# Semaphore thresholds for the triangle masks in the per-head stick-breaking loop

A Trainium2 kernel in raw Bass, reviewed for correctness before it was run.

## The reference

~~~python
import math
import jax, jax.numpy as jnp
from jax import lax
import numpy as np
D_MODEL = 2048
BATCH = 1
SEQ = 512
DEPTH = 1
CHUNK = 64
D_MIX = D_MODEL
SB_HEADS = 8
SB_HEAD_DIM = 128
D_SB = SB_HEADS * SB_HEAD_DIM
POOL_WINDOWS = (2, 4, 8, 16)
POOL_GROUPS = len(POOL_WINDOWS)
D_POOL = D_MIX - D_SB
POOL_GROUP = D_POOL // POOL_GROUPS
D_IN = 4 * D_SB + 2 * D_POOL
Q_BLOCK = 128
EPS = 1e-6
kernel_name = "hybrid_stickbreak_pool_block"
def _rmsnorm(x, gain):
    x32 = x.astype(jnp.float32)
    y = x32 * lax.rsqrt(jnp.mean(x32 * x32, axis=-1, keepdims=True) + EPS)
    return (y * gain.astype(jnp.float32)).astype(x.dtype)
def _stick_breaking(q, k, v):
    b, h, s, dh = q.shape
    nb = s // Q_BLOCK
    scale = 1.0 / math.sqrt(dh)
    k_pos = jnp.arange(s, dtype=jnp.int32)
    q_blocks = q.reshape(b, h, nb, Q_BLOCK, dh).transpose(2, 0, 1, 3, 4)
    starts = jnp.arange(nb, dtype=jnp.int32) * Q_BLOCK
    def block(args):
        q_blk, start = args
        q_pos = start + jnp.arange(Q_BLOCK, dtype=jnp.int32)
        z = jnp.einsum('bhqd,bhkd->bhqk', q_blk, k,
                       preferred_element_type=jnp.float32) * scale
        mask = k_pos[None, :] < q_pos[:, None]
        log_keep = jnp.where(mask, jax.nn.log_sigmoid(-z), 0.0)
        log_after = lax.cumsum(log_keep, axis=3, reverse=True) - log_keep
        a = jnp.where(mask, jnp.exp(jax.nn.log_sigmoid(z) + log_after), 0.0)
        return jnp.einsum('bhqk,bhkd->bhqd', a.astype(v.dtype), v)
    out = lax.map(block, (q_blocks, starts))
    return out.transpose(1, 2, 0, 3, 4).reshape(b, h, s, dh)
def _multiscale_pool(u, w_pool, pool_scale):
    b, s, _ = u.shape
    u32 = u.astype(jnp.float32)
    c = jnp.cumsum(u32, axis=1)
    t = jnp.arange(s, dtype=jnp.int32)
    outs = []
    for g, w in enumerate(POOL_WINDOWS):
        sl = slice(g * POOL_GROUP, (g + 1) * POOL_GROUP)
        cg = c[:, :, sl]
        lag = jnp.pad(cg[:, :s - w], ((0, 0), (w, 0), (0, 0)))
        count = jnp.minimum(t + 1, w).astype(jnp.float32)[None, :, None]
        mixed = (cg - lag) / count - u32[:, :, sl]
        outs.append(jnp.einsum('bsc,cd->bsd', mixed, w_pool[g].astype(jnp.float32)))
    y = jnp.concatenate(outs, axis=-1) * pool_scale.astype(jnp.float32)
    return y.astype(u.dtype)
def setup_inputs(seed: int = 0) -> dict:
    key = jax.random.key(seed)
    ks = jax.random.split(key, 8)
    x = jax.random.normal(ks[0], (BATCH, SEQ, D_MODEL), jnp.float32)
    pre_norm_gain = 1.0 + 0.05 * jax.random.normal(ks[1], (DEPTH, D_MODEL), jnp.float32)
    w_in = jax.random.normal(ks[2], (DEPTH, D_MODEL, D_IN), jnp.float32) * D_MODEL ** -0.5
    w_pool = jax.random.normal(ks[3], (DEPTH, POOL_GROUPS, POOL_GROUP, POOL_GROUP), jnp.float32) * POOL_GROUP ** -0.5
    pool_scale = 1.0 + 0.1 * jax.random.normal(ks[4], (DEPTH, D_POOL), jnp.float32)
    w_out = jax.random.normal(ks[5], (DEPTH, D_MIX, D_MODEL), jnp.float32) * D_MIX ** -0.5
    post_norm_gain = 1.0 + 0.05 * jax.random.normal(ks[6], (DEPTH, D_MODEL), jnp.float32)
    return {"x": x, "pre_norm_gain": pre_norm_gain, "w_in": w_in, "w_pool": w_pool,
            "pool_scale": pool_scale, "w_out": w_out, "post_norm_gain": post_norm_gain}
def reference(x, pre_norm_gain, w_in, w_pool, pool_scale, w_out, post_norm_gain):
    b, s, _ = x.shape
    split_at = [D_SB, 2 * D_SB, 3 * D_SB, 4 * D_SB, 4 * D_SB + D_POOL]
    h = x
    for layer in range(DEPTH):
        hn = _rmsnorm(h, pre_norm_gain[layer])
        proj = jnp.einsum('bsd,de->bse', hn, w_in[layer])
        q, k, v, g_a, u_b, g_b = jnp.split(proj, split_at, axis=-1)
        def heads(t):
            return t.reshape(b, s, SB_HEADS, SB_HEAD_DIM).transpose(0, 2, 1, 3)
        y_a = _stick_breaking(heads(q), heads(k), heads(v))
        y_a = y_a.transpose(0, 2, 1, 3).reshape(b, s, D_SB) * jax.nn.silu(g_a)
        y_b = _multiscale_pool(u_b, w_pool[layer], pool_scale[layer]) * jax.nn.silu(g_b)
        mix = jnp.concatenate([y_a, y_b], axis=-1)
        out = jnp.einsum('bse,ed->bsd', mix, w_out[layer])
        h = h + _rmsnorm(out, post_norm_gain[layer])
    return h
_drawn_inputs = setup_inputs
def setup_inputs(seed=0):
    import zlib
    import numpy as np
    out = dict(_drawn_inputs(seed))
    spreads = {}
    factors = {}
    for name, (base, spread) in spreads.items():
        noise = np.random.default_rng([zlib.crc32(name.encode()), seed]).standard_normal(out[name].shape)
        drawn = base * np.exp(spread * noise) if base else spread * noise
        out[name] = __import__('jax').numpy.asarray(drawn.astype(out[name].dtype))
    for name, factor in factors.items():
        out[name] = (out[name] * factor).astype(out[name].dtype)
    return out
~~~

## The kernel before

This version failed with a data race:

~~~text
RaceCondition: Single-core race (core 0)
READ(tri) without proper synchronization with prior op WRITE(tri) which is Pool instruction #16, but this READ is only synchronized with Pool instructions through #15.
Prior Instruction I-1191 :  PL TensorScalarAffineSelect out=[dt.float32@tri_set+896:[[1280, 128], [1, 256]]] in=[R[Pool_zero], dt.float32@tri_set+896:[[1280, 128], [1, 256]]] base=0 pattern=[[0, 2], [1, 128]] channel_multiplier=-1 compare_op=AluOpType.is_gt fill_value=nan  update:S[softplus_masked]++1
Current Instruction I-386 : ACT Activation wait:S[softplus_masked]>=R[Activation_tmp_368] out=[dt.float32r@tri_hi_set:[[1280, 128], [1, 1280]]] in=[dt.float32@tri_set:[[1280, 128], [1, 1280]], 0, 1, 0] func=ActivationFunctionType.Copy  update:S[softplus_hi]++1
~~~

~~~python
from contextlib import ExitStack
import concourse.bass as bass
from concourse import mybir
F32 = mybir.dt.float32
F32R = mybir.dt.float32r
ACT = mybir.ActivationFunctionType
ALU = mybir.AluOpType
AX_X = mybir.AxisListType.X
P = 128
BANK = 512
SEQ = 512
D = 2048
KT = D // P
HEADS = 8
HD = 128
D_SB = HEADS * HD
GROUPS = 4
WINDOWS = (2, 4, 8, 16)
MAX_WINDOW = WINDOWS[-1]
TT = SEQ // P
CHUNK = 2048
KC = CHUNK // BANK
KK = KT // KC
V_CHUNKS = (D_SB // BANK) * KK
PER_HEAD = 5
HEAD_CHUNKS = PER_HEAD * HEADS
OUT_CHUNKS = (D // BANK) * KK
SCALE = float(HD) ** -0.5
EPS = 1e-6
WIDTH = [SEQ - P * b for b in range(TT)]
START = [0, BANK, 2 * BANK, BANK + WIDTH[1]]
TRI_COLS = sum(WIDTH)
def hybrid_layer(nc, xT, x, pre_gain, w_v, w_heads, w_pool, pool_scale, w_out, post_gain, out):
    with ExitStack() as ctx:
        def sb(name, shape, dt=F32, scope=ctx):
            return scope.enter_context(nc.sbuf_tensor(name, shape, dt))
        def sem(name):
            return ctx.enter_context(nc.semaphore(name))
        act_hi = sb("act_hi", [P, KT * SEQ], F32R)
        act_lo = sb("act_lo", [P, KT * SEQ], F32R)
        w_hi = [sb(f"w_hi{i}", [P, CHUNK], F32R) for i in range(2)]
        w_lo = [sb(f"w_lo{i}", [P, CHUNK], F32R) for i in range(2)]
        w_raw = [sb(f"w_raw{i}", [P, CHUNK]) for i in range(2)]
        mix = sb("mix", [P, KT * SEQ])
        post_gain_rows = sb("post_gain_rows", [P, D])
        rstd_rows = sb("rstd_rows", [P, SEQ])
        rstd_col = sb("rstd_col", [P, TT])
        ms_col = sb("ms_col", [P, TT])
        neg_half = sb("neg_half", [P, 1])
        ones_col = sb("ones_col", [P, 1])
        pre_gain_col = sb("pre_gain_col", [P, KT])
        pool_scale_col = sb("pool_scale_col", [P, 2 * GROUPS])
        count_fix = sb("count_fix", [P, GROUPS * MAX_WINDOW])
        inv_window = sb("inv_window", [P, GROUPS])
        positions = sb("positions", [P, MAX_WINDOW])
        out_ss = sb("out_ss", [P, TT * 4])
        out_ms = sb("out_ms", [P, TT])
        out_rstd = sb("out_rstd", [P, TT])
        neg_tri = sb("neg_tri", [P, P], F32R)
        neg_ones = sb("neg_ones", [P, P], F32R)
        heads_scope = ExitStack()
        v_rows = sb("v_rows", [P, TT * D_SB], scope=heads_scope)
        q_hi = sb("q_hi", [P, SEQ], F32R, heads_scope)
        q_lo = sb("q_lo", [P, SEQ], F32R, heads_scope)
        k_hi = sb("k_hi", [P, SEQ], F32R, heads_scope)
        k_lo = sb("k_lo", [P, SEQ], F32R, heads_scope)
        tri_hi = sb("tri_hi", [P, TRI_COLS], F32R, heads_scope)
        tri_lo = sb("tri_lo", [P, TRI_COLS], F32R, heads_scope)
        tri = sb("tri", [P, TRI_COLS], scope=heads_scope)
        drained = sb("drained", [P, SEQ], scope=heads_scope)
        work = sb("work", [P, SEQ], scope=heads_scope)
        cumsum = sb("cumsum", [P, MAX_WINDOW + SEQ], scope=heads_scope)
        mixed_hi = sb("mixed_hi", [P, SEQ], F32R, heads_scope)
        mixed_lo = sb("mixed_lo", [P, SEQ], F32R, heads_scope)
        wp_raw = sb("wp_raw", [P, 2 * P], scope=heads_scope)
        heads_scope.close()
        w_hi += [sb(f"w_hi{i}", [P, CHUNK], F32R) for i in (2, 3)]
        w_lo += [sb(f"w_lo{i}", [P, CHUNK], F32R) for i in (2, 3)]
        square = [tri[:, 0:SEQ], tri[:, SEQ:2 * SEQ]]
        ss_part = work
        eye = drained[:, 0:P]
        rstd_diag = cumsum[:, 0:SEQ]
        ones_sq = v_rows[:, TT * D_SB - P:]
        fill = tri[:, 2 * SEQ:2 * SEQ + P]
        ps = ctx.enter_context(nc.psum_tensor("ps", [P, 8 * BANK], F32))
        def bank(i):
            return ps[:, i * BANK:(i + 1) * BANK]
        ROWS = 0
        scores = ps[:, 0:TRI_COLS]
        Y = 3
        ACC = 4
        POOL = 6
        ms_ps = ps[:, POOL * BANK:POOL * BANK + TT]
        rstd_ps = bank(POOL + 1)
        small_loaded = sem("small_loaded")
        rows_gain_loaded = sem("rows_gain_loaded")
        X_PIECES = [(0, 2), (2, 4), (4, 8), (8, 12), (12, 16)]
        x_loaded = [sem(f"x_loaded{i}") for i in range(len(X_PIECES))]
        raw_loaded = [sem(f"raw_loaded{i}") for i in range(2)]
        wp_loaded = sem("wp_loaded")
        out_stored = sem("out_stored")
        w_hi_done = sem("w_hi_done")
        w_split = sem("w_split")
        chunk_done = sem("chunk_done")
        x_hi_done = sem("x_hi_done")
        x_split = sem("x_split")
        squared = sem("squared")
        ss_added = sem("ss_added")
        pool_const = sem("pool_const")
        pool_woken = sem("pool_woken")
        vec_const = sem("vec_const")
        eye_ready = sem("eye_ready")
        ms_summed = sem("ms_summed")
        ms_ready = sem("ms_ready")
        rstd_ready = sem("rstd_ready")
        diag_ready = sem("diag_ready")
        rstd_spread = sem("rstd_spread")
        qk_scaled = sem("qk_scaled")
        qk_hi_done = sem("qk_hi_done")
        qk_ready = sem("qk_ready")
        scores_done = sem("scores_done")
        z_abs = sem("z_abs")
        z_exp = sem("z_exp")
        z_ln = sem("z_ln")
        softplus_done = sem("softplus_done")
        softplus_masked = sem("softplus_masked")
        softplus_hi = sem("softplus_hi")
        softplus_ready = sem("softplus_ready")
        v_hi_done = sem("v_hi_done")
        v_ready = sem("v_ready")
        wp_hi_done = sem("wp_hi_done")
        wp_ready = sem("wp_ready")
        logits_done = sem("logits_done")
        weights_exp = sem("weights_exp")
        weights_masked = sem("weights_masked")
        weights_hi = sem("weights_hi")
        weights_ready = sem("weights_ready")
        y_done = sem("y_done")
        y_free = sem("y_free")
        gate_drained = sem("gate_drained")
        gate_abs = sem("gate_abs")
        gate_exp = sem("gate_exp")
        gate_ln = sem("gate_ln")
        gate_logsig = sem("gate_logsig")
        gate_sig = sem("gate_sig")
        gate_done = sem("gate_done")
        u_drained = sem("u_drained")
        u_summed = sem("u_summed")
        u_window = sem("u_window")
        u_fixed = sem("u_fixed")
        u_mixed = sem("u_mixed")
        mixed_hi_done = sem("mixed_hi_done")
        mixed_ready = sem("mixed_ready")
        pool_done = sem("pool_done")
        pool_free = sem("pool_free")
        mix_hi_done = sem("mix_hi_done")
        mix_split = sem("mix_split")
        rows_done = sem("rows_done")
        rows_free = sem("rows_free")
        rows_squared = sem("rows_squared")
        out_summed = sem("out_summed")
        out_ms_ready = sem("out_ms_ready")
        out_rstd_ready = sem("out_rstd_ready")
        final_done = sem("final_done")
        POOL_CONSTS = 4
        H0 = V_CHUNKS
        O0 = V_CHUNKS + HEAD_CHUNKS
        N_CHUNKS = O0 + OUT_CHUNKS
        def act_tile(t, k):
            return t[:, k * SEQ:(k + 1) * SEQ]
        block = ctx.enter_context(nc.Block())
        @block.sync
        def _(sp):
            for n in range(V_CHUNKS):
                if n >= 2:
                    sp.wait_ge(w_split, n - 1)
                sp.dma_start(w_raw[n % 2][:, :], w_v[n]).then_inc(raw_loaded[n % 2], 16)
                if n == 0:
                    sp.dma_start(pool_scale_col[:, :], pool_scale).then_inc(small_loaded, 16)
                if n == 3:
                    sp.dma_start(post_gain_rows[:, :],
                                 post_gain.partition_broadcast(P)).then_inc(rows_gain_loaded, 16)
            with sp.Fori(0, HEADS // 2) as i:
                for j in range(2):
                    for m in range(PER_HEAD):
                        at = PER_HEAD * j + m
                        n = H0 + 2 * PER_HEAD * i + at
                        sp.wait_ge(w_split, n - 1)
                        sp.dma_start(w_raw[at % 2][:, :],
                                     w_heads[2 * PER_HEAD * i + at]).then_inc(raw_loaded[at % 2], 16)
                        if m == 1:
                            sp.wait_ge(wp_ready, 2 * i + j)
                            sp.dma_start(wp_raw[:, :], w_pool[2 * i + j]).then_inc(wp_loaded, 16)
            with sp.Fori(0, OUT_CHUNKS // 4) as dc:
                for kk in range(4):
                    sp.wait_ge(w_split, O0 + 4 * dc + kk - 1)
                    sp.dma_start(w_raw[kk % 2][:, :], w_out[4 * dc + kk]).then_inc(raw_loaded[kk % 2], 16)
            for s in range(2):
                sp.wait_ge(w_split, N_CHUNKS - 1 + s)
                sp.dma_start(w_raw[s][:, :], x[s]).then_inc(raw_loaded[s], 16)
            for s in range(TT):
                for half in range(2):
                    sp.wait_ge(final_done, 2 * s + half + 1)
                    a = half * D // 2
                    sp.dma_start(out[s][:, a:a + D // 2],
                                 mix[:, s * D + a:s * D + a + D // 2]).then_inc(out_stored, 16)
                if s + 2 < TT:
                    sp.dma_start(w_raw[s % 2][:, :], x[s + 2]).then_inc(raw_loaded[s % 2], 16)
            sp.wait_ge(out_stored, 16 * 2 * TT)
        @block.scalar
        def _(act):
            act.dma_start(pre_gain_col[:, :], pre_gain).then_inc(small_loaded, 16)
            for i, (a, b) in enumerate(X_PIECES):
                act.dma_start(mix[:, a * SEQ:b * SEQ], xT[:, a * SEQ:b * SEQ]).then_inc(x_loaded[i], 16)
            act.preload_act_table_set("natural_log_exp_and_others")
            def w_hi_of(n, raw, slot, count):
                act.wait_ge(raw_loaded[raw], 16 * count)
                act.activation(w_hi[slot][:, :], w_raw[raw][:, :], ACT.Copy).then_inc(w_hi_done, 1)
            def x_hi_of(piece):
                act.wait_ge(x_loaded[piece], 16)
                for k in range(*X_PIECES[piece]):
                    act.activation(act_tile(act_hi, k), act_tile(mix, k), ACT.Copy,
                                   scale=pre_gain_col[:, k:k + 1]).then_inc(x_hi_done, 1)
            def square_of(k):
                if k >= 3:
                    act.wait_ge(ss_added, k - 2)
                dst = ss_part[:, :] if k == 0 else square[k % 2]
                act.activation(dst, act_tile(mix, k), ACT.Square).then_inc(squared, 1)
            act.wait_ge(small_loaded, 32)
            x_hi_of(0)
            w_hi_of(0, 0, 0, 1)
            x_hi_of(1)
            x_hi_of(2)
            w_hi_of(1, 1, 1, 1)
            x_hi_of(3)
            x_hi_of(4)
            for k in range(KT // 2):
                square_of(k)
            for n in range(V_CHUNKS):
                act.wait_ge(chunk_done, n + 1)
                w_hi_of(n + 2, n % 2, n % 2, (n + 2) // 2 + 1)
                if n == 0:
                    for k in range(KT // 2, KT):
                        square_of(k)
            def gate(h, which):
                n = 2 * h + which + 1
                act.wait_ge(gate_drained, n)
                act.activation(work[:, :], drained[:, :], ACT.Abs).then_inc(gate_abs, 1)
                act.wait_ge(gate_abs, n)
                act.activation(work[:, :], work[:, :], ACT.Exp, scale=-1.0).then_inc(gate_exp, 1)
                act.wait_ge(gate_exp, n)
                act.activation(work[:, :], work[:, :], ACT.Ln, bias=1.0).then_inc(gate_ln, 1)
                act.wait_ge(gate_logsig, n)
                act.activation(work[:, :], work[:, :], ACT.Exp).then_inc(gate_sig, 1)
            with act.Fori(0, HEADS // 2) as i:
                for j in range(2):
                    h = 2 * i + j
                    for m in range(PER_HEAD):
                        at = PER_HEAD * j + m
                        n = H0 + 2 * PER_HEAD * i + at
                        act.wait_ge(chunk_done, n + 1)
                        w_hi_of(n + 2, at % 2, at % 2, PER_HEAD * i + (H0 + at + 2) // 2 + 1)
                        if m == 1:
                            act.wait_ge(scores_done, h + 1)
                            act.activation(tri[:, :], scores, ACT.Abs).then_inc(z_abs, 1)
                            act.wait_ge(z_abs, h + 1)
                            act.activation(tri[:, :], tri[:, :], ACT.Exp, scale=-1.0).then_inc(z_exp, 1)
                            act.wait_ge(z_exp, h + 1)
                            act.activation(tri[:, :], tri[:, :], ACT.Ln, bias=1.0).then_inc(z_ln, 1)
                        if m == 2:
                            act.wait_ge(softplus_masked, h + 1)
                            act.activation(tri_hi[:, :], tri[:, :], ACT.Copy).then_inc(softplus_hi, 1)
                            gate(h, 0)
                        if m == 3:
                            act.wait_ge(logits_done, h + 1)
                            act.activation(tri[:, :], scores, ACT.Exp).then_inc(weights_exp, 1)
                            act.wait_ge(weights_masked, h + 1)
                            act.activation(tri_hi[:, :], tri[:, :], ACT.Copy).then_inc(weights_hi, 1)
                        if m == 4:
                            gate(h, 1)
            act.wait_ge(gate_done, 2 * HEADS)
            for k in range(KT):
                if k == KT - 2:
                    act.wait_ge(pool_free, 2 * GROUPS)
                act.activation(act_tile(act_hi, k), act_tile(mix, k), ACT.Copy).then_inc(mix_hi_done, 1)
            def rows_square(s, dc):
                act.activation(bank(ACC + s), bank(ROWS + s), ACT.Square,
                               accum_out=out_ss[:, bass.ds(4 * s + dc, 1)]).then_inc(rows_squared, 1)
            with act.Fori(0, 3) as dc:
                for kk in range(KK):
                    n = O0 + KK * dc + kk
                    if kk == 3:
                        for s in range(TT - 1):
                            act.wait_ge(rows_done, 3 * (2 + dc) + s + 1)
                            rows_square(s, dc)
                    act.wait_ge(chunk_done, n + 1)
                    w_hi_of(n + 2, kk % 2, kk % 2, 2 * dc + (O0 + kk + 2) // 2 + 1)
                rows_square(TT - 1, dc)
            for i in (2, 3):
                n = N_CHUNKS - 4 + i
                w_hi_of(n, i % 2, i, n // 2 + 1)
            for s in range(TT):
                act.wait_ge(rows_done, 3 * 5 + s + 1)
                rows_square(s, 3)
        @block.vector
        def _(dve):
            dve.memset(neg_half[:, :], -0.5).then_inc(vec_const, 1)
            dve.memset(ones_col[:, :], 1.0).then_inc(vec_const, 1)
            dve.memset(ones_sq, 1.0).then_inc(vec_const, 1)
            for g, w in enumerate(WINDOWS):
                dve.memset(inv_window[:, g:g + 1], 1.0 / w).then_inc(vec_const, 1)
            VEC = 3 + GROUPS
            def w_lo_of(n, raw, slot):
                dve.wait_ge(w_hi_done, n + 1)
                dve.tensor_tensor(w_lo[slot][:, :], w_raw[raw][:, :], w_hi[slot][:, :].bitcast(F32),
                                  ALU.subtract).then_inc(w_split, 1)
            def x_lo_of(piece):
                for k in range(*X_PIECES[piece]):
                    dve.wait_ge(x_hi_done, k + 1)
                    dve.scalar_tensor_tensor(act_tile(act_lo, k), act_tile(mix, k),
                                             pre_gain_col[:, k:k + 1],
                                             act_tile(act_hi, k).bitcast(F32),
                                             ALU.mult, ALU.subtract).then_inc(x_split, 1)
            def add_square(k):
                dve.wait_ge(squared, k + 1)
                if k >= 2:
                    dve.wait_ge(ss_added, k - 1)
                dve.tensor_tensor(ss_part[:, :], ss_part[:, :], square[k % 2],
                                  ALU.add).then_inc(ss_added, 1)
            dve.wait_ge(small_loaded, 32)
            x_lo_of(0)
            w_lo_of(0, 0, 0)
            x_lo_of(1)
            x_lo_of(2)
            w_lo_of(1, 1, 1)
            x_lo_of(3)
            x_lo_of(4)
            for k in range(1, KT // 2):
                add_square(k)
            dve.wait_ge(pool_const, 1)
            dve.reciprocal(positions[:, :], positions[:, :]).then_inc(vec_const, 1)
            dve.wait_ge(vec_const, VEC + 1)
            for g, w in enumerate(WINDOWS):
                dve.tensor_scalar(count_fix[:, g * MAX_WINDOW:(g + 1) * MAX_WINDOW], positions[:, :],
                                  float(w), 1.0, ALU.mult, ALU.max).then_inc(vec_const, 1)
            def v_rows_of(g, s):
                if s < TT - 1:
                    dve.wait_ge(rows_done, 3 * g + s + 1)
                else:
                    dve.wait_ge(chunk_done, KK * (g + 1))
                ins = dve.tensor_scalar(v_rows[:, s * D_SB + g * BANK:s * D_SB + (g + 1) * BANK],
                                        bank(ROWS + s), rstd_col[:, s:s + 1], None, ALU.mult)
                ins.then_inc(rows_free, 1)
            for n in range(V_CHUNKS):
                w_lo_of(n + 2, n % 2, n % 2)
                if n == 0:
                    for k in range(KT // 2, KT):
                        add_square(k)
                if n == 2:
                    dve.wait_ge(ms_summed, 1)
                    dve.tensor_scalar(ms_col[:, :], ms_ps, 1.0 / D, EPS, ALU.mult,
                                      ALU.add).then_inc(ms_ready, 1)
                    dve.wait_ge(rstd_ready, 1)
                    dve.wait_ge(eye_ready, 2)
                    for s in range(TT):
                        dve.tensor_scalar(rstd_diag[:, s * P:(s + 1) * P], eye, rstd_col[:, s:s + 1],
                                          None, ALU.mult).then_inc(diag_ready, 1)
                    for s in range(TT):
                        v_rows_of(0, s)
                if n == 3:
                    dve.wait_ge(rstd_spread, 1)
                    dve.tensor_copy(rstd_rows[:, :], rstd_ps).then_inc(rstd_ready, 1)
                    dve.memset(cumsum[:, 0:MAX_WINDOW], 0.0).then_inc(vec_const, 1)
                if n == V_CHUNKS - 2:
                    for s in range(TT):
                        v_rows_of(1, s)
            dve.wait_ge(rstd_ready, 2)
            dve.wait_ge(rows_free, 2 * TT)
            dve.wait_ge(vec_const, VEC + 2 + GROUPS)
            def drain_qk(at, n, count, hi, lo, scale):
                dve.wait_ge(chunk_done, n + 1)
                if hi is q_hi:
                    dve.wait_ge(gate_done, count - 1)
                else:
                    dve.wait_ge(qk_ready, count - 1)
                dve.scalar_tensor_tensor(drained[:, :], bank(ACC + at % 2), scale, rstd_rows[:, :],
                                         ALU.mult, ALU.mult).then_inc(qk_scaled, 1)
                dve.wait_ge(qk_scaled, count)
                dve.tensor_copy(hi[:, :], drained[:, :]).then_inc(qk_hi_done, 1)
                dve.wait_ge(qk_hi_done, count)
                dve.tensor_tensor(lo[:, :], drained[:, :], hi[:, :].bitcast(F32),
                                  ALU.subtract).then_inc(qk_ready, 1)
            def drain_gate(at, n):
                dve.wait_ge(chunk_done, n + 1)
                dve.tensor_tensor(drained[:, :], bank(ACC + at % 2), rstd_rows[:, :],
                                  ALU.mult).then_inc(gate_drained, 1)
            def gate(h, which, tile):
                n = 2 * h + which + 1
                dve.wait_ge(gate_ln, n)
                dve.scalar_tensor_tensor(work[:, :], drained[:, :], 0.0, work[:, :],
                                         ALU.min, ALU.subtract).then_inc(gate_logsig, 1)
                dve.wait_ge(gate_sig, n)
                dve.tensor_tensor(mix[:, bass.ds(tile * SEQ, SEQ)], drained[:, :], work[:, :],
                                  ALU.mult).then_inc(gate_done, 1)
            with dve.Fori(0, HEADS // 2) as i:
                lagged = dve.snap(dve.to_reg(MAX_WINDOW - (2 << i)), min_val=0, max_val=MAX_WINDOW - 2)
                for j in range(2):
                    h = 2 * i + j
                    at = PER_HEAD * j
                    n = H0 + 2 * PER_HEAD * i + at
                    drain_qk(at, n, 2 * h + 1, q_hi, q_lo, SCALE)
                    w_lo_of(n + 2, at % 2, at % 2)
                    at, n = at + 1, n + 1
                    drain_qk(at, n, 2 * h + 2, k_hi, k_lo, 1.0)
                    w_lo_of(n + 2, at % 2, at % 2)
                    dve.wait_ge(z_ln, h + 1)
                    dve.scalar_tensor_tensor(tri[:, :], scores, 0.0, tri[:, :],
                                             ALU.max, ALU.add).then_inc(softplus_done, 1)
                    at, n = at + 1, n + 1
                    drain_gate(at, n)
                    w_lo_of(n + 2, at % 2, at % 2)
                    dve.wait_ge(softplus_hi, h + 1)
                    dve.tensor_tensor(tri_lo[:, :], tri[:, :], tri_hi[:, :].bitcast(F32),
                                      ALU.subtract).then_inc(softplus_ready, 1)
                    dve.wait_ge(v_hi_done, h + 1)
                    dve.tensor_tensor(q_lo[:, :].rearrange("p (b d) -> p b d", b=TT),
                                      v_rows[:, :].rearrange("p (b c) -> p b c", b=TT)
                                      [:, :, bass.ds(h * HD, HD)],
                                      q_hi[:, :].rearrange("p (b d) -> p b d", b=TT).bitcast(F32),
                                      ALU.subtract).then_inc(v_ready, 1)
                    dve.wait_ge(wp_hi_done, h + 1)
                    dve.tensor_tensor(k_lo[:, 0:2 * P], wp_raw[:, :], k_hi[:, 0:2 * P].bitcast(F32),
                                      ALU.subtract).then_inc(wp_ready, 1)
                    gate(h, 0, h)
                    at, n = at + 1, n + 1
                    dve.wait_ge(chunk_done, n + 1)
                    dve.wait_ge(gate_done, 2 * h + 1)
                    dve.tensor_tensor(drained[:, :], bank(ACC + at % 2), rstd_rows[:, :],
                                      ALU.mult).then_inc(u_drained, 1)
                    dve.wait_ge(u_drained, h + 1)
                    dve.tensor_tensor_scan(cumsum[:, MAX_WINDOW:], ones_col[:, 0:1].to_broadcast([P, SEQ]),
                                           drained[:, :], 0.0, ALU.mult, ALU.add).then_inc(u_summed, 1)
                    w_lo_of(n + 2, at % 2, at % 2)
                    dve.wait_ge(u_summed, h + 1)
                    dve.tensor_tensor(work[:, :], cumsum[:, MAX_WINDOW:],
                                      cumsum[:, bass.ds(lagged, SEQ)],
                                      ALU.subtract).then_inc(u_window, 1)
                    dve.wait_ge(u_window, h + 1)
                    dve.tensor_tensor(work[:, 0:MAX_WINDOW], work[:, 0:MAX_WINDOW],
                                      count_fix[:, bass.ds(i * MAX_WINDOW, MAX_WINDOW)],
                                      ALU.mult).then_inc(u_fixed, 1)
                    dve.wait_ge(u_fixed, h + 1)
                    dve.scalar_tensor_tensor(work[:, :], work[:, :], inv_window[:, bass.ds(i, 1)],
                                             drained[:, :], ALU.mult, ALU.subtract).then_inc(u_mixed, 1)
                    dve.wait_ge(u_mixed, h + 1)
                    dve.tensor_copy(mixed_hi[:, :], work[:, :]).then_inc(mixed_hi_done, 1)
                    dve.wait_ge(mixed_hi_done, h + 1)
                    dve.tensor_tensor(mixed_lo[:, :], work[:, :], mixed_hi[:, :].bitcast(F32),
                                      ALU.subtract).then_inc(mixed_ready, 1)
                    dve.wait_ge(weights_hi, h + 1)
                    dve.tensor_tensor(tri_lo[:, :], tri[:, :], tri_hi[:, :].bitcast(F32),
                                      ALU.subtract).then_inc(weights_ready, 1)
                    at, n = at + 1, n + 1
                    dve.wait_ge(mixed_ready, h + 1)
                    drain_gate(at, n)
                    w_lo_of(n + 2, at % 2, at % 2)
                    dve.wait_ge(y_done, h + 1)
                    dve.tensor_tensor(mix[:, bass.ds(h * SEQ, SEQ)], bank(Y),
                                      mix[:, bass.ds(h * SEQ, SEQ)], ALU.mult).then_inc(y_free, 1)
                    gate(h, 1, HEADS + h)
                    if j == 1:
                        dve.wait_ge(pool_done, i + 1)
                        dve.wait_ge(gate_done, 2 * h + 2)
                        for t in range(2):
                            rows = mix[:, bass.ds((HEADS + 2 * i + t) * SEQ, SEQ)]
                            dve.scalar_tensor_tensor(rows, bank(POOL + t),
                                                     pool_scale_col[:, bass.ds(2 * i + t, 1)], rows,
                                                     ALU.mult, ALU.mult).then_inc(pool_free, 1)
            for k in range(KT):
                dve.wait_ge(mix_hi_done, k + 1)
                dve.tensor_tensor(act_tile(act_lo, k), act_tile(mix, k),
                                  act_tile(act_hi, k).bitcast(F32),
                                  ALU.subtract).then_inc(mix_split, 1)
            def rows_gain(s, dc):
                dve.tensor_tensor(mix[:, bass.ds(s * D + dc * BANK, BANK)], bank(ROWS + s),
                                  post_gain_rows[:, bass.ds(dc * BANK, BANK)],
                                  ALU.mult).then_inc(rows_free, 1)
            dve.wait_ge(rows_gain_loaded, 16)
            dve.wait_ge(mix_split, KT)
            with dve.Fori(0, 3) as dc:
                for kk in range(KK):
                    n = O0 + KK * dc + kk
                    if kk == 3:
                        for s in range(TT - 1):
                            dve.wait_ge(rows_squared, 4 * dc + s + 1)
                            rows_gain(s, dc)
                    w_lo_of(n + 2, kk % 2, kk % 2)
                dve.wait_ge(rows_squared, 4 * dc + TT)
                rows_gain(TT - 1, dc)
            for i in (2, 3):
                w_lo_of(N_CHUNKS - 4 + i, i % 2, i)
            for s in range(TT):
                dve.wait_ge(rows_done, 3 * 5 + s + 1)
                rows_gain(s, 3)
                dve.wait_ge(rows_squared, 12 + s + 1)
                dve.tensor_reduce(out_ms[:, s:s + 1], out_ss[:, 4 * s:4 * s + 4], AX_X,
                                  ALU.add).then_inc(out_summed, 1)
                dve.wait_ge(out_summed, s + 1)
                dve.tensor_scalar(out_ms[:, s:s + 1], out_ms[:, s:s + 1], 1.0 / D, EPS,
                                  ALU.mult, ALU.add).then_inc(out_ms_ready, 1)
                dve.wait_ge(out_rstd_ready, s + 1)
                dve.wait_ge(raw_loaded[s % 2], 16 * (N_CHUNKS // 2 + s // 2 + 1))
                dve.wait_ge(rows_free, 2 * TT + 12 + s + 1)
                for half in range(2):
                    rows = mix[:, s * D + half * D // 2:s * D + (half + 1) * D // 2]
                    dve.scalar_tensor_tensor(rows, rows, out_rstd[:, s:s + 1],
                                             w_raw[s % 2][:, half * D // 2:(half + 1) * D // 2],
                                             ALU.mult, ALU.add).then_inc(final_done, 1)
        @block.gpsimd
        def _(pool):
            pool.iota(positions[:, :], [[1, MAX_WINDOW]], base=1, channel_multiplier=0,
                      allow_small_or_imprecise_dtypes=True).then_inc(pool_const, 1)
            pool.memset(eye, 0.0).then_inc(eye_ready, 1)
            pool.wait_ge(eye_ready, 1)
            pool.affine_select(out=eye, in_=eye, compare_op=ALU.not_equal, fill=1.0, base=0,
                               pattern=[[-1, P]], channel_multiplier=1).then_inc(eye_ready, 1)
            pool.memset(fill, -1.0).then_inc(pool_const, 1)
            pool.wait_ge(pool_const, 2)
            pool.tensor_copy(neg_ones[:, :], fill).then_inc(pool_const, 1)
            pool.affine_select(out=neg_tri[:, :], in_=fill, compare_op=ALU.is_ge, fill=0.0, base=0,
                               pattern=[[-1, P]], channel_multiplier=1).then_inc(pool_const, 1)
            pool.wait_ge(ms_ready, 1)
            pool.wait_ge(vec_const, 1)
            pool.tensor_tensor(rstd_col[:, :], ms_col[:, :], neg_half[:, 0:1].to_broadcast([P, TT]),
                               ALU.pow).then_inc(rstd_ready, 1)
            def mask(done):
                for first, step in ((START[0], START[1] - START[0]), (START[3], START[2] - START[3])):
                    sq = tri[:, first:first + 2 * step].rearrange("p (b c) -> p b c", b=2)[:, :, 0:P]
                    pool.affine_select(out=sq, in_=sq, compare_op=ALU.is_gt, fill=0.0, base=0,
                                       pattern=[[0, 2], [1, P]], channel_multiplier=-1).then_inc(done, 1)
            with pool.Fori(0, HEADS // 2) as i:
                for j in range(2):
                    h = 2 * i + j
                    pool.wait_ge(scores_done, h + 1)
                    pool.tensor_copy(q_hi[:, :].rearrange("p (b d) -> p b d", b=TT),
                                     v_rows[:, :].rearrange("p (b c) -> p b c", b=TT)
                                     [:, :, bass.ds(h * HD, HD)]).then_inc(v_hi_done, 1)
                    pool.wait_ge(wp_loaded, 16 * (h + 1)).then_inc(pool_woken, 1)
                    pool.tensor_copy(k_hi[:, 0:2 * P], wp_raw[:, :]).then_inc(wp_hi_done, 1)
                    pool.wait_ge(softplus_done, h + 1).then_inc(pool_woken, 1)
                    mask(softplus_masked)
                    pool.wait_ge(weights_exp, h + 1).then_inc(pool_woken, 1)
                    mask(weights_masked)
            for s in range(TT):
                pool.wait_ge(out_ms_ready, s + 1)
                pool.tensor_tensor(out_rstd[:, s:s + 1], out_ms[:, s:s + 1], neg_half[:, 0:1],
                                   ALU.pow).then_inc(out_rstd_ready, 1)
        @block.tensor
        def _(pe):
            def three(dst, sta, mov, first, last):
                pe.matmul(dst, sta[0], mov[0], start=first, stop=False, skip_group_check=True)
                pe.matmul(dst, sta[0], mov[1], start=False, stop=False, skip_group_check=True)
                return pe.matmul(dst, sta[1], mov[0], start=False, stop=last, skip_group_check=True)
            def both(pair, a, b):
                return pair[0][:, a:b], pair[1][:, a:b]
            acts = (act_hi, act_lo)
            ws = list(zip(w_hi, w_lo))
            def rows_tile(s, kk, slot):
                for k in range(KC):
                    a = (kk * KC + k) * SEQ + s * P
                    mm = three(bank(ROWS + s), both(acts, a, a + P),
                               both(ws[slot], k * BANK, (k + 1) * BANK),
                               kk == 0 and k == 0, kk == KK - 1 and k == KC - 1)
                return mm
            for g in range(2):
                for kk in range(KK):
                    n = KK * g + kk
                    pe.wait_ge(w_split, n + 1)
                    if g == 0:
                        pe.wait_ge(x_split, KC * (kk + 1))
                    for s in range(TT):
                        if kk == 0 and g == 1:
                            pe.wait_ge(rows_free, s + 1)
                        mm = rows_tile(s, kk, n % 2)
                        if kk == KK - 1 and s < TT - 1:
                            mm.then_inc(rows_done, 1)
                    mm.then_inc(chunk_done, 1)
                    if n == 2:
                        pe.wait_ge(ss_added, KT - 1)
                        pe.wait_ge(vec_const, 3)
                        for s in range(TT):
                            mm = pe.matmul(ms_ps[:, s:s + 1], ss_part[:, s * P:(s + 1) * P],
                                           ones_col[:, 0:1], start=True, stop=True)
                        mm.then_inc(ms_summed, 1)
                    if n == 3:
                        pe.wait_ge(diag_ready, TT)
                        pe.matmul(rstd_ps, ones_sq, rstd_diag, start=True,
                                  stop=True).then_inc(rstd_spread, 1)
            def column_tiles(at, k0, k1):
                for k in range(k0, k1):
                    mm = three(bank(ACC + at % 2), both(ws[at % 2], k * P, (k + 1) * P),
                               both(acts, k * SEQ, (k + 1) * SEQ), k == 0, k == KT - 1)
                return mm
            def tri_part(b, skip=0):
                return START[b] + skip * P, START[b] + WIDTH[b]
            def qk(h):
                pe.wait_ge(qk_ready, 2 * h + 2)
                for b in range(TT):
                    a, z = tri_part(b)
                    mm = three(ps[:, a:z], both((k_hi, k_lo), b * P, (b + 1) * P),
                               both((q_hi, q_lo), b * P, SEQ), b < 3, False)
                mm.then_inc(scores_done, 1)
            def suffix_sums(h):
                pe.wait_ge(softplus_ready, h + 1)
                for b in range(TT):
                    for later in range(b, TT):
                        a, z = tri_part(b, later - b)
                        src, end = tri_part(later)
                        sta = neg_tri if later == b else neg_ones
                        pe.matmul(ps[:, a:z], sta[:, :], tri_hi[:, src:end], start=False,
                                  stop=False, skip_group_check=True)
                        mm = pe.matmul(ps[:, a:z], sta[:, :], tri_lo[:, src:end], start=False,
                                       stop=later == TT - 1, skip_group_check=True)
                mm.then_inc(logits_done, 1)
            def weighted_values(h):
                pe.wait_ge(weights_ready, h + 1)
                pe.wait_ge(v_ready, h + 1)
                pe.wait_ge(y_free, h)
                for b in range(TT):
                    a, z = tri_part(b)
                    mm = three(bank(Y)[:, b * P:], both((q_hi, q_lo), b * P, (b + 1) * P),
                               both((tri_hi, tri_lo), a, z), b == 0, b == TT - 1)
                mm.then_inc(y_done, 1)
            def pool_tiles(i, j):
                pe.wait_ge(mixed_ready, 2 * i + j + 1)
                pe.wait_ge(wp_ready, 2 * i + j + 1)
                if j == 0:
                    pe.wait_ge(pool_free, 2 * i)
                for t in range(2):
                    mm = three(bank(POOL + t), both((k_hi, k_lo), t * P, (t + 1) * P),
                               both((mixed_hi, mixed_lo), 0, SEQ), j == 0, j == 1)
                if j == 1:
                    mm.then_inc(pool_done, 1)
            pe.wait_ge(pool_const, POOL_CONSTS)
            with pe.Fori(0, HEADS // 2) as i:
                for j in range(2):
                    h = 2 * i + j
                    for m in range(PER_HEAD):
                        at = PER_HEAD * j + m
                        n = H0 + 2 * PER_HEAD * i + at
                        pe.wait_ge(w_split, n + 1)
                        if m == 0:
                            pe.wait_ge(u_drained, h)
                        if m == 1:
                            pe.wait_ge(gate_drained, 2 * h)
                        if m == 2:
                            pe.wait_ge(qk_scaled, 2 * h + 1)
                        if m == 3:
                            pe.wait_ge(qk_scaled, 2 * h + 2)
                        if m == 4:
                            pe.wait_ge(gate_drained, 2 * h + 1)
                        if m == 2:
                            column_tiles(at, 0, KT // 2)
                            qk(h)
                            column_tiles(at, KT // 2, KT).then_inc(chunk_done, 1)
                        else:
                            column_tiles(at, 0, KT).then_inc(chunk_done, 1)
                        if m == 3:
                            suffix_sums(h)
                    weighted_values(h)
                    pool_tiles(i, j)
            with pe.Fori(0, 3) as dc:
                for kk in range(KK):
                    n = O0 + KK * dc + kk
                    pe.wait_ge(w_split, n + 1)
                    pe.wait_ge(mix_split, KC * (kk + 1))
                    for s in range(TT):
                        if kk == 0:
                            pe.wait_ge(rows_free, 4 * dc + s + 5)
                        mm = rows_tile(s, kk, kk % 2)
                        if kk == KK - 1 and s < TT - 1:
                            mm.then_inc(rows_done, 1)
                    mm.then_inc(chunk_done, 1)
            for s in range(TT):
                pe.wait_ge(rows_free, 4 * 3 + s + 5)
                for kk in range(KK):
                    if s == 0:
                        pe.wait_ge(w_split, N_CHUNKS - KK + kk + 1)
                    mm = rows_tile(s, kk, kk)
                mm.then_inc(rows_done, 1)
def kernel(x, pre_norm_gain, w_in, w_pool, pool_scale, w_out, post_norm_gain):
    import numpy as np
    import concourse.bacc as bacc
    from concourse.bass_utils import run_bass_kernel_spmd
    x, w_in, w_out = np.asarray(x)[0], np.asarray(w_in)[0], np.asarray(w_out)[0]
    w_pool = np.asarray(w_pool)[0]
    def features_first(a):
        return a.reshape(-1, P, a.shape[-1]).transpose(1, 0, 2)
    def moving(w):
        c = w.reshape(KT // KC, KC, P, -1, BANK).transpose(3, 0, 2, 1, 4)
        return c.reshape(-1, P, CHUNK)
    parts = w_in.reshape(KT, P, 6, HEADS, P).transpose(3, 2, 1, 0, 4)
    heads = parts[:, [0, 1, 3, 4, 5]].reshape(HEAD_CHUNKS, P, CHUNK)
    arrays = {
        "xT": features_first(x.T).reshape(P, KT * SEQ),
        "x": x.reshape(TT, P, D),
        "pre_gain": np.asarray(pre_norm_gain).reshape(KT, P).T,
        "w_v": moving(w_in[:, 2 * D_SB:3 * D_SB]),
        "w_heads": heads,
        "w_pool": w_pool.reshape(2 * GROUPS, P, 2 * P),
        "pool_scale": np.asarray(pool_scale).reshape(2 * GROUPS, P).T,
        "w_out": moving(w_out),
        "post_gain": np.asarray(post_norm_gain).reshape(D),
    }
    arrays = {name: np.ascontiguousarray(a) for name, a in arrays.items()}
    nc = bacc.Bacc("TRN2", target_bir_lowering=False, num_devices=1)
    args = {name: nc.dram_tensor(name, a.shape, F32, kind="ExternalInput").ap()
            for name, a in arrays.items()}
    out = nc.dram_tensor("out", (TT, P, D), F32, kind="ExternalOutput").ap()
    hybrid_layer(nc, out=out, **args)
    result = run_bass_kernel_spmd(nc, [arrays], core_ids=[0])
    return result.results[0]["out"].reshape(1, SEQ, D)
~~~

## The change

The block computes stick-breaking attention, multiscale pooling, gating and the output projection as a hand-synchronised kernel with fp32r hi/lo splits. GpSimd masks the four diagonal blocks of `tri` with two `affine_select` instructions, and each one raises the mask semaphore. The change makes ScalarE wait for both increments of head `h`, `2 * h + 2`, before it rounds the masked triangle into `tri_hi`. It does so for the softplus pass and for the weights pass.

~~~diff
--- before.py
+++ after.py
@@ -267,15 +267,15 @@
                             act.activation(tri[:, :], tri[:, :], ACT.Exp, scale=-1.0).then_inc(z_exp, 1)
                             act.wait_ge(z_exp, h + 1)
                             act.activation(tri[:, :], tri[:, :], ACT.Ln, bias=1.0).then_inc(z_ln, 1)
                         if m == 2:
-                            act.wait_ge(softplus_masked, h + 1)
+                            act.wait_ge(softplus_masked, 2 * h + 2)
                             act.activation(tri_hi[:, :], tri[:, :], ACT.Copy).then_inc(softplus_hi, 1)
                             gate(h, 0)
                         if m == 3:
                             act.wait_ge(logits_done, h + 1)
                             act.activation(tri[:, :], scores, ACT.Exp).then_inc(weights_exp, 1)
-                            act.wait_ge(weights_masked, h + 1)
+                            act.wait_ge(weights_masked, 2 * h + 2)
                             act.activation(tri_hi[:, :], tri[:, :], ACT.Copy).then_inc(weights_hi, 1)
                         if m == 4:
                             gate(h, 1)
             act.wait_ge(gate_done, 2 * HEADS)
~~~

## The check

The check is the build for the chip, then a run in the instruction-level simulator with its race detector on. The run must end, and the outputs must be finite and agree with the reference within bounds. The ways it can end:

A. it passes
B. a data race: two accesses to the same memory (SBUF, PSUM or DRAM) that nothing orders, a PSUM bank conflict among them
C. a semaphore race: a wait that different increments can meet, or an increment or clear that is not ordered with a wait and can change what the wait sees
D. deadlock or hang: instructions wait on each other for ever, whether the build finds the cycle, the simulator stops, or the run times out
E. NaN or inf turns up in an output or on the way
F. wrong values: finite, but they differ from the reference by more than the check allows
G. a read of memory that was never written or still holds another tile's data, or an access out of bounds
H. the build refuses the kernel: no space, an operand or instruction that the hardware rules do not allow, or a check of the builder such as low-precision accumulation
I. the chip stops the program with an error

## The review, before the run

**Changed waits.** `mask(done)` loops over two pairs, and each `affine_select` ends in `.then_inc(done, 1)`, so each head adds 2. After head h the count is 2h+2: 2 at h=0, 16 at h=7. Only Pool raises these two semaphores and only ScalarE waits on them, so no other increment can meet the wait. The first select covers columns 0–127 and 512–639, the second 896–1151. Those are the four diagonal blocks, and the two outputs are disjoint.

**`tri` and `tri_hi`.**
- DVE reads `tri` after `softplus_hi` or `weights_hi`, and so inherits both masks through ScalarE.
- The `ACT.Exp` overwrite of `tri` follows `logits_done`. PE reached that after `softplus_ready`, so the DVE read is finished.
- The next head's Abs follows `scores_done`, which sits behind `weighted_values` and `weights_ready`.
- `tri_lo` is rewritten only after `weights_hi`, hence after the suffix matmuls.

**`q_hi`/`k_hi` reuse.** Pool overwrites them after `scores_done`. DVE refills `q_hi` after `y_done`. It refills `k_hi` after a later `chunk_done`, which PE raises after `pool_tiles`. `mixed_hi` is covered the same way.

**`work` and `drained`.** `gate_done`, `gate_sig`, `u_summed` and `mixed_ready` are among the waits that order the handovers, same-engine ones included.

**PSUM in the head loop.**
- ACC banks alternate. The `u_drained`, `gate_drained` and `qk_scaled` waits each name the drain of chunk n-2.
- Score blocks 1 and 3 share bank 1. `b < 3` starts block 1 and clears the whole bank's bits, so block 3 overwrites and then accumulates. The Trainium skill's PSUM page gives this bank-wide clearing.
- Y is guarded by `y_free` and the pool banks by `pool_free` at 2i.

**Counts.**
- `rows_free` is 8 after V, and the output loop waits 4dc+s+5: 5–8, 9–12, 13–16, then 17–20.
- `rows_done` is 6 after V and 15 after three output groups; the tail waits 16–19.
- `w_hi_of` load counts equal (n+2)//2+1.
- The x loads on each raw slot are numbers 33 and 34, matching `N_CHUNKS // 2 + s // 2 + 1`.

**Deadlock.** Tracing m=0..4 across SP, ACT, DVE, Pool and PE finds no cycle. The `w_hi_of` for chunk n+2 always precedes ScalarE's blocking wait on scores or logits. Pool's `wp_loaded` wait depends only on the previous head's `wp_ready` and on SP's earlier `w_split` waits.

**SBUF aliases.** `w_hi[2:4]` and `w_lo[2:4]` cover head-phase storage. ScalarE has passed `gate_done` 16 and `pool_free` 8, and DVE has passed `y_done` and `pool_done`, before either writes there.

**Values.**
- `neg_tri` holds -1 where k' >= k, so the logits are z minus the inclusive suffix softplus, which equals the reference.
- Masked exponentials stay finite and become 0.
- `lagged` is 14, 12, 8, 0; 14+512 fits in 528 columns, and the leading 16 are zeroed.
- The `fill_value=nan` in the earlier message stands beside operand `R[Pool_zero]`, so the fill most likely comes from that register. That reading is not proved by the code.

**Least trusted place.** In the last output group ScalarE waits `rows_done, 3 * 5 + s + 1` and runs `rows_square(s, 3)`. DVE waits the same value and runs `rows_gain(s, 3)`. Both read `bank(ROWS + s)`, and nothing orders them; DVE waits `rows_squared` only afterwards. The three earlier groups do wait `rows_squared` first, where PE's reuse of the bank needs it. The PSUM page says two engines reading one bank and quadrant at once collide on silicon. Neither access writes the bank, so an ordinary memory race detector has nothing to report. A bank checker that counts reads would stop here.

Chances: A 70%, B 15%, C 2%, D 3%, E 3%, F 4%, G 1%, H 1%, I 1%.

Forecast: A

## The result

The version failed with a data race.

~~~text
PsumBankConflict: PSUM bank conflict (core 0): Activation READ(ps) and the earlier DVE READ(ps) both use PSUM bank 0, partitions 0-31, and nothing orders them: the earlier instruction is DVE instruction #359 and engine Activation is only synchronized with DVE instructions through #358. Two engines may not access one 2048-byte PSUM bank within the same 32-partition quadrant at the same time, reads included and whether or not their bytes overlap (here partitions 0-127 on DVE and 0-127 on Activation): the bank is one single-ported RAM per partition and the hardware does not arbitrate. On trn2 the NEFF runs to completion and NRT reports TRAINIUM_NC_ERROR_TYPE_PSUM_COLLISION (NRT_EXEC_COMPLETED_WITH_ERR, code 1004), a colliding read can return corrupted data and a colliding Activation or DVE write is mostly dropped; measured for every pairing of a PE write, an Activation read or write and a DVE read or write in one block, clean across quadrants and across banks. Order the two with a semaphore wait, or put them on different banks. (neuron-cc's scheduler fences such pairs, in a pass concourse does not run; Tile serializes the accesses to each PSUM bank.)
Prior Instruction I-1110 : DVE TensorTensor wait:S[rows_done]>=16 out=[dt.float32@mix_set+1536:[[8192, 128], [1, 512]]] in=[dt.float32@ps_set:[[4096, 128], [1, 512]], dt.float32@post_gain_rows_set+1536:[[2048, 128], [1, 512]]] op=AluOpType.mult  update:S[rows_free]++1
Current Instruction I-597 : ACT Activation wait:S[rows_done]>=16 out=[dt.float32@ps_set+2048:[[4096, 128], [1, 512]], dt.float32@out_ss_set+3:[[16, 128], [1, 1]]] in=[dt.float32@ps_set:[[4096, 128], [1, 512]], 0, 1, 0] func=ActivationFunctionType.Square  update:S[rows_squared]++1
~~~

## The repair

A later version passed the same check. Against the failing version:

~~~diff
--- before.py
+++ after.py
@@ -500,9 +500,8 @@
             for i in (2, 3):
                 w_lo_of(N_CHUNKS - 4 + i, i % 2, i)
             for s in range(TT):
-                dve.wait_ge(rows_done, 3 * 5 + s + 1)
+                dve.wait_ge(rows_squared, 12 + s + 1)
                 rows_gain(s, 3)
-                dve.wait_ge(rows_squared, 12 + s + 1)
                 dve.tensor_reduce(out_ms[:, s:s + 1], out_ss[:, 4 * s:4 * s + 4], AX_X,
                                   ALU.add).then_inc(out_summed, 1)
                 dve.wait_ge(out_summed, s + 1)
~~~

## Why

**The fault** is in the tail of the output projection, in lines the change did not touch. After its `Fori` over three groups, ScalarE runs for each `s`:

`act.wait_ge(rows_done, 3 * 5 + s + 1)`
`rows_square(s, 3)`

VectorE runs for the same `s`:

`dve.wait_ge(rows_done, 3 * 5 + s + 1)`
`rows_gain(s, 3)`

Both helpers read `bank(ROWS + s)`. Both waits are met by the same matmul increment. VectorE's next wait, `dve.wait_ge(rows_squared, 12 + s + 1)`, comes after `rows_gain`. ScalarE has no wait on `rows_free` in this stretch. So each engine is ordered after PE, and neither is ordered after the other.

**The message is the trip `s = 0`.**
- Both instructions wait `rows_done` >= 16, which is 3 * 5 + 0 + 1.
- Both read `ps_set` at column 0, which is bank 0.
- The VectorE output starts at `mix` column 1536 = 0 * D + 3 * BANK.
- The ScalarE accumulator goes to `out_ss` column 3 = 4 * 0 + 3.

**The limit of what ScalarE knew.** ScalarE was synchronised with VectorE only through #358, and the conflicting read is #359. This fits the code. PE waits `w_split` up to `N_CHUNKS` before it raises `rows_done` to 16, and the last `w_lo_of` is VectorE's instruction just before `rows_gain(0, 3)`. Through `rows_done`, ScalarE therefore learns of that `w_lo_of` and of nothing later.

**Why only the tail.** In the three earlier groups VectorE waits `rows_squared`, at `4 * dc + s + 1` or `4 * dc + TT`, before `rows_gain`. VectorE's read of the bank then follows ScalarE's. In the tail the corresponding wait came after `rows_gain(s, 3)`, just before the `tensor_reduce` of `out_ss`.

**The repair** replaces the wait on `rows_done` before `rows_gain(s, 3)` with `dve.wait_ge(rows_squared, 12 + s + 1)` and drops the later copy.
- The count holds. The three groups raise `rows_squared` 4 times each, giving 12, and only ScalarE raises it. So 12 + s + 1 is reached exactly when the tail's `rows_square(s, 3)` completes.
- Dropping the `rows_done` wait loses nothing, since ScalarE waited for that value before squaring.
- The `tensor_reduce` stays ordered after the square, because the wait now stands earlier on the same engine.
- No cycle arises. ScalarE's tail squares wait only on `rows_done`. PE's tail waits reach at most `rows_free` 20, which is 8 from the V phase plus 12 from the three groups.

This is a real ordering of the two reads, so it cures the fault and does not merely silence the checker. The later version passed the same check.

**What has nothing to do with it.** The two mask waits raised to `2 * h + 2` do not bear on this failure. Each head adds two increments, and the earlier `tri` race no longer appears: the run got past the head loop to the tail. The tail fault was already in the version before, hidden behind the earlier failure.

The trips `s = 1` to 3 carry the same missing order. The run stopped at the first, so their reports were not run.

## On a chip

It would very likely do harm on a chip. The Trainium skill's PSUM page reports that a ScalarE read overlapping a VectorE read of one bank and quadrant raised `PSUM_COLLISION` on every measured execute, ended with status 1004 and mostly returned wrong data. Here one increment releases both reads, but this kernel itself was not run on hardware.

## The review in hindsight

The review found the exact place and named it as least trusted: "Both read `bank(ROWS + s)`, and nothing orders them". It then forecast A, with 15% on B.

The step that went wrong is "Neither access writes the bank, so an ordinary memory race detector has nothing to report." It allowed for "a bank checker that counts reads" but bet, without evidence, on a detector that knows only read-write and write-write pairs, although ending B of the printed check names a PSUM bank conflict. The Trainium skill's PSUM page, which the review itself cited, counts reads against reads as a hardware error. An unordered pair was therefore a real fault on the chip, and a race check for that chip could be expected to cover it.

The review also explained away the contrast with the earlier groups, which wait `rows_squared` "where PE's reuse of the bank needs it". That reason is true but incomplete, since the same wait also keeps the two reads apart.

The analysis of the changed waits, 2h+2 per head, was right.

## What to carry to other kernels

In PSUM, order every pair of accesses by different engines to one bank and 32-partition quadrant, two reads included. When two engines wait on the same producer semaphore and then read the same bank, look for a wait of one on the other before the second read. Compare a peeled last trip with the loop body: a wait placed before an access in the loop and after it in the tail deserves a reason. A fix that clears the first reported race says nothing about code that runs later.
